# A change to a kernel

A Trainium2 kernel in Tile. Each change is traced through the code before it is run; then its result is given, and at the end why.

## The inputs

From the reference program:

~~~python
D_MODEL = 1024
BATCH = 1
SEQ = 512
DEPTH = 2
N_EVEN = (DEPTH + 1) // 2
N_ODD = DEPTH // 2
ATTN_HEADS = 4
QK_DIM = 64
V_DIM = 2 * QK_DIM
ATTN_WIDTH = ATTN_HEADS * V_DIM
Q_BLOCK = 128
LRU_WIDTH = D_MODEL // 2
LRU_HEADS = 4
LRU_HEAD_DIM = LRU_WIDTH // LRU_HEADS
CONV_WIDTH = 4
LRU_C = 8.0
LRU_MIN_RAD = 0.9
LRU_MAX_RAD = 0.999
Q_COLS = ATTN_HEADS * 2 * QK_DIM
K_COLS = ATTN_HEADS * 2 * QK_DIM
V_COLS = ATTN_WIDTH
IN_COLS = Q_COLS + K_COLS + V_COLS + 2 * LRU_WIDTH
MIX_WIDTH = ATTN_WIDTH + LRU_WIDTH
FOURIER_GROUPS = 4
FOURIER_GROUP_DIM = D_MODEL // FOURIER_GROUPS
D_FF = -(-8 * D_MODEL // (3 * 256)) * 256
EPS = 1e-6
kernel_name = 'hybrid_diffattn_rglru_fnet_encoder'
_drawn_inputs = setup_inputs
def setup_inputs(seed: int = 0) -> dict:
    key = jax.random.key(seed)
    ks = jax.random.split(key, 24)
    f32 = jnp.float32
    D = D_MODEL
    nrm = lambda k, shape, s: jax.random.normal(k, shape, f32) * s
    gain = lambda k, shape: 1.0 + 0.05 * jax.random.normal(k, shape, f32)
    rad2 = jax.random.uniform(ks[20], (N_EVEN, 2, LRU_WIDTH), f32,
                              LRU_MIN_RAD ** 2, LRU_MAX_RAD ** 2)
    a0 = jnp.sqrt(rad2)
    return {
        'x': jax.random.normal(ks[0], (BATCH, SEQ, D), f32),
        'ln_mix_pre': gain(ks[1], (DEPTH, D)),
        'ln_mix_post': gain(ks[2], (DEPTH, D)),
        'ln_ffn_pre': gain(ks[3], (DEPTH, D)),
        'ln_ffn_post': gain(ks[4], (DEPTH, D)),
        'w_in': nrm(ks[5], (N_EVEN, D, IN_COLS), D ** -0.5),
        'w_mix_out': nrm(ks[6], (N_EVEN, MIX_WIDTH, D), MIX_WIDTH ** -0.5),
        'lambda_q1': nrm(ks[7], (N_EVEN, QK_DIM), 0.1),
        'lambda_k1': nrm(ks[8], (N_EVEN, QK_DIM), 0.1),
        'lambda_q2': nrm(ks[9], (N_EVEN, QK_DIM), 0.1),
        'lambda_k2': nrm(ks[10], (N_EVEN, QK_DIM), 0.1),
        'attn_subln': gain(ks[11], (N_EVEN, V_DIM)),
        'conv_w': nrm(ks[12], (N_EVEN, CONV_WIDTH, LRU_WIDTH), CONV_WIDTH ** -0.5),
        'conv_b': nrm(ks[13], (N_EVEN, LRU_WIDTH), 0.01),
        'lru_w_a': nrm(ks[14], (N_EVEN, 2, LRU_HEADS, LRU_HEAD_DIM, LRU_HEAD_DIM), LRU_HEAD_DIM ** -0.5),
        'lru_b_a': nrm(ks[15], (N_EVEN, 2, LRU_WIDTH), 0.01),
        'lru_w_i': nrm(ks[16], (N_EVEN, 2, LRU_HEADS, LRU_HEAD_DIM, LRU_HEAD_DIM), LRU_HEAD_DIM ** -0.5),
        'lru_b_i': nrm(ks[17], (N_EVEN, 2, LRU_WIDTH), 0.01),
        'lru_lambda': jnp.log(a0) - jnp.log1p(-a0),
        'w_fourier_out': nrm(ks[18], (N_ODD, D, D), D ** -0.5),
        'w_ffn_gate': nrm(ks[19], (DEPTH, D, D_FF), D ** -0.5),
        'w_ffn_up': nrm(ks[21], (DEPTH, D, D_FF), D ** -0.5),
        'w_ffn_down': nrm(ks[22], (DEPTH, D_FF, D), D_FF ** -0.5),
    }
def setup_inputs(seed=0):
    import zlib
    import numpy as np
    out = dict(_drawn_inputs(seed))
    spreads = {}
    factors = {'lambda_q2': 5.371,
     'lambda_k2': 26.618,
     'lru_b_a': 51.938,
     'lru_b_i': 31.575,
     'lambda_q1': 64.0,
     'lambda_k1': 64.0}
    for name, (base, spread) in spreads.items():
        noise = np.random.default_rng([zlib.crc32(name.encode()), seed]).standard_normal(out[name].shape)
        drawn = base * np.exp(spread * noise) if base else spread * noise
        out[name] = __import__('jax').numpy.asarray(drawn.astype(out[name].dtype))
    for name, factor in factors.items():
        out[name] = (out[name] * factor).astype(out[name].dtype)
    return out
~~~

## The kernel

This version passes the check below. Lines that stand in the diff are not repeated here, as marked.

~~~python
import math
from contextlib import ExitStack
import numpy as np
import concourse.bass as bass
import concourse.tile as tile
from concourse import mybir
from concourse._compat import with_exitstack
from concourse.masks import make_identity
F32 = mybir.dt.float32
F32R = mybir.dt.float32r
AF = mybir.ActivationFunctionType
ALU = mybir.AluOpType
AX = mybir.AxisListType
P = 128
D = 1024
S = 512
NT = S // P
KD = D // P
DFF = 2816
NF = DFF // P
HEADS = 4
QK = 64
# ... lines 23 to 30 stand in the diff
    ctx: ExitStack,
    tc: tile.TileContext,
    x, ln_mix_pre, ln_mix_post, ln_ffn_pre, ln_ffn_post, w_in, w_mix_out,
    lambda_q1, lambda_k1, lambda_q2, lambda_k2, attn_subln, conv_w, conv_b,
    lru_w_a, lru_b_a, lru_w_i, lru_b_i, lru_lambda, w_fourier_out,
    w_ffn_gate, w_ffn_up, w_ffn_down, alibi, dft_pos, dft_ch,
    out,
):
    nc = tc.nc
    V, A, G, T = nc.vector, nc.scalar, nc.gpsimd, nc.tensor
    const = ctx.enter_context(tc.tile_pool(name="const", bufs=1))
# ... lines 42 to 59 stand in the diff
        return small.tile([P, n], F32, name=nm(name), tag=f"sm{n}")
    def f(ap):
        return ap.bitcast(F32)
    sets = {"name": None, "prev": [], "cur": []}
    def act(out_, in_, func, name, **kw):
        ins = A.activation(out_, in_, func, **kw)
        if sets["name"] != name:
            sets.update(name=name, prev=sets["cur"], cur=[])
        for b in sets["prev"]:
            tc.add_manual_dep(
                ins.ins, b.name,
                mybir.DependencyInfo(mybir.DependencyClass.NoSync, mybir.DependencyReason.DATA),
                reason="table order",
# ... lines 73 to 84 stand in the diff
        T.matmul(ps, lhsT=l[1], rhs=r[0], start=False, stop=stop)
    def gbc(ap, l, name, eng=G):
        g = gpool.tile([P, D], F32, name=nm(name), tag="g")
        eng.dma_start(g, ap[l:l + 1, :].broadcast_to([P, D]))
        return g
    xt = [xpool.tile([P, D], F32, name=f"x{t}", tag=f"x{t}") for t in range(NT)]
    def load_x(t):
# ... lines 92 to 109 stand in the diff
            units.append(unit_cols(w_ffn_gate[l], u * 256))
            units.append(unit_cols(w_ffn_up[l], u * 256))
        for u in range(NF // 2):
            units.append(unit_rows(w_ffn_down[l], u * 256))
    ffn_units(0)
    for u in range(4):
        units.append(unit_rows(w_fourier_out, u * 256))
    ffn_units(1)
    prepped = {}
    emitted = [0]
    consumed = [0]
    def prep_one():
        i = emitted[0]
        if i >= len(units):
            return
        emitted[0] += 1
        kind, ap = units[i]
        halves = []
        for h in range(2):
            raw = raws.tile([P, 1024], F32, name=nm("raw"), tag="raw")
            if kind == "c":
                nc.sync.dma_start(raw.rearrange("p (k c) -> p k c", c=256), ap[:, 4 * h:4 * h + 4, :])
            elif kind == "r":
                nc.sync.dma_start(raw, ap[:, h, :])
# ... lines 134 to 141 stand in the diff
    def next_unit(ahead=3):
        i = consumed[0]
        consumed[0] += 1
        while emitted[0] <= i + ahead and emitted[0] < len(units):
            prep_one()
        return prepped.pop(i)
    def wcol(unit, kt, c0, n):
        hi, lo = unit[kt // 4]
        o = (kt % 4) * 256 + c0
        return hi[:, o:o + n], lo[:, o:o + n]
    ident = const.tile([P, P], F32, name="ident")
    make_identity(nc, ident)
    mhalf = const.tile([P, 4], F32, name="mhalf")
    V.memset(mhalf, -0.5)
    def inv_sqrt(m):
        r = sm("r")
        G.tensor_tensor(out=r, in0=m, in1=mhalf[:, 0:1], op=ALU.pow)
        return r
    def inv_rms(ssa, ssb, n):
        m0, m = sm("m"), sm("m")
        V.tensor_scalar(out=m0, in0=ssa, scalar1=n * EPS, scalar2=None, op0=ALU.add)
        V.tensor_scalar(out=m, in0=ssb, scalar1=m0, scalar2=1.0 / n, op0=ALU.add, op1=ALU.mult)
        return inv_sqrt(m)
    def pre_stats(t, junk):
        ss = [sm("ss"), sm("ss")]
        for h in range(2):
            A.activation(junk[h], xt[t][:, h * S:(h + 1) * S], AF.Square, accum_out=ss[h])
        return inv_rms(ss[0], ss[1], D)
    hn = {}
    def new_hn():
        hn["hi"] = hpool.tile([P, KD, S], F32R, name=nm("hnhi"), tag="hnhi")
        hn["lo"] = hpool.tile([P, KD, S], F32R, name=nm("hnlo"), tag="hnlo")
    def hns(kt, c0=0, n=S):
# ... lines 175 to 181 stand in the diff
            V.scalar_tensor_tensor(out=xs_[h], in0=xt[t][:, sl], scalar=r, in1=g[:, sl], op0=ALU.mult, op1=ALU.mult)
        xn[t] = xs_
    def turn_x(t):
        for h, xh in enumerate(xn.pop(t)):
            pt = bank("pT")
            for k in range(4):
                T.transpose(pt[:, k * P:(k + 1) * P], xh[:, k * P:(k + 1) * P], ident)
            dst = slice(t * P, (t + 1) * P)
# ... lines 190 to 196 stand in the diff
        r = inv_rms(ss[0], ss[1], D)
        for h in range(2):
            sl = slice(h * S, (h + 1) * S)
# ... lines 200 to 206 stand in the diff
        ls = {}
        def w_of(i):
# ... lines 209 to 223 stand in the diff
        for t in range(NT):
            for h in range(2):
                for i in range(nk - tail, nk):
                    mm3(ps[t][h], [a[:, t * P:(t + 1) * P] for a in ls[i]],
                        [b[:, h * S:(h + 1) * S] for b in ws[i]], i == 0, i == nk - 1)
                if late and t >= 2 and h == 0:
                    late(t - 2)
            finish(t, ps[t])
        if late:
            deferred.extend((lambda: late(2), lambda: late(3)))
    deferred = []
    def col_tiles(unit_list, consume, halves):
        if halves:
            pss = [bank("pc") for _ in unit_list]
            for h in range(2):
                for (u, c), ps in zip(unit_list, pss):
                    for kt in range(KD):
                        mm3(ps[:, h * 256:(h + 1) * 256], wcol(u, kt, c, P), hns(kt, h * 256, 256), kt == 0, kt == KD - 1)
                    if deferred and (h == 1 or c == P):
                        deferred.pop(0)()
            for i, ps in enumerate(pss):
                consume(i, ps)
        else:
            for i, (u, c) in enumerate(unit_list):
                ps = bank("pc")
# ... lines 249 to 265 stand in the diff
    V.memset(vrows, 0.0)
    for name, ap in (
        ("cw", conv_w[0].rearrange("k (c p) -> (k c) p", p=P)),
        ("cb", conv_b[0].rearrange("(c p) -> c p", p=P)),
        ("ba", lru_b_a[0].rearrange("d (c p) -> (d c) p", p=P)),
        ("bi", lru_b_i[0].rearrange("d (c p) -> (d c) p", p=P)),
        ("lamv", lru_lambda[0].rearrange("d (c p) -> (d c) p", p=P)),
        ("subg", attn_subln[0].rearrange("(c p) -> c p", p=P)),
        ("g1", ln_mix_pre[1].rearrange("(c p) -> c p", p=P)),
    ):
        n = ap.shape[0]
        nc.sync.dma_start(vrows[row0:row0 + n, :], ap)
        vecs[name] = (row0, n)
        row0 += n
    lv = const.tile([P, 4, QK], F32, name="lv")
    for n, ap in enumerate((lambda_q1, lambda_k1, lambda_q2, lambda_k2)):
        nc.sync.dma_start(lv[:, n, :], ap[0:1, :].broadcast_to([P, QK]))
    uxr = [next_unit(), next_unit()]
    xc, xcs = [None] * 4, [None] * 4
    vcols = const.tile([P, P], F32, name="vcols")
    cw, cb, ba, bi, lamv, subg, g1 = (vcols[:, r:r + n] for r, n in vecs.values())
    def turn_vecs():
# ... lines 288 to 312 stand in the diff
        V.tensor_tensor(out=lj, in0=lv[:, 2 * m, :], in1=lv[:, 2 * m + 1, :], op=ALU.mult)
        V.reduce_sum(out=lam2[:, m:m + 1], in_=lj, axis=AX.X)
    elam = const.tile([P, 2], F32, name="elam")
    act(elam, lam2, AF.Exp, "exp")
    nlam = const.tile([P, 1], F32, name="nlam")
    V.scalar_tensor_tensor(out=nlam, in0=elam[:, 0:1], scalar=LAM_INIT, in1=elam[:, 1:2], op0=ALU.add, op1=ALU.subtract)
    V.tensor_scalar(out=nlam, in0=nlam, scalar1=-1.0, scalar2=None, op0=ALU.mult)
    subg2 = const.tile([P, 1], F32, name="subg2")
    V.tensor_scalar(out=subg2, in0=subg, scalar1=1.0 - LAM_INIT, scalar2=None, op0=ALU.mult)
    n8 = [const.tile([P, 8], F32, name=f"n8_{i}") for i in range(6)]
    V.tensor_scalar(out=n8[0], in0=lamv, scalar1=-1.0, scalar2=None, op0=ALU.mult)
    V.tensor_tensor(out=n8[1], in0=lamv, in1=n8[0], op=ALU.max)
    act(n8[2], n8[1], AF.Exp, "exp", scale=-1.0)
    V.tensor_scalar(out=n8[3], in0=n8[2], scalar1=2.0, scalar2=None, op0=ALU.add)
    V.reciprocal(n8[3], n8[3])
    V.tensor_tensor(out=n8[3], in0=n8[2], in1=n8[3], op=ALU.mult)
    V.tensor_tensor(out=n8[4], in0=n8[3], in1=n8[3], op=ALU.mult)
    V.memset(n8[5], 2.0 / 19.0)
    for k in (17, 15, 13, 11, 9, 7, 5, 3, 1):
        V.tensor_tensor(out=n8[5], in0=n8[5], in1=n8[4], op=ALU.mult)
        V.tensor_scalar(out=n8[5], in0=n8[5], scalar1=2.0 / k, scalar2=None, op0=ALU.add)
    V.tensor_tensor(out=n8[5], in0=n8[5], in1=n8[3], op=ALU.mult)
    V.tensor_scalar(out=n8[0], in0=n8[0], scalar1=0.0, scalar2=None, op0=ALU.max)
    V.tensor_tensor(out=n8[5], in0=n8[5], in1=n8[0], op=ALU.add)
    cl = const.tile([P, 8], F32, name="cl")
# ... lines 338 to 365 stand in the diff
        V.tensor_scalar(out=r, in0=th, scalar1=1.0, scalar2=None, op0=ALU.add)
        V.scalar_tensor_tensor(out=th, in0=th, scalar=2.0, in1=th, op0=ALU.add, op1=ALU.mult)
        lru_ac[d, c] = (r, th, ix)
    hsum = [None] * 4
    def lru_root(d, c):
        a_, q, ix = lru_ac[d, c]
        act(q, q, AF.Sqrt, "sqrt", scale=-1.0)
        G.tensor_tensor(out=ix, in0=ix, in1=q, op=ALU.mult)
    def lru_scan(d, c):
        a_, q, u = lru_ac.pop((d, c))
        if d == 0:
            V.tensor_tensor_scan(out=u, data0=a_, data1=u, initial=0.0, op0=ALU.mult, op1=ALU.add)
            hsum[c] = u
        else:
            V.tensor_tensor_scan(out=u[:, ::-1], data0=a_[:, ::-1], data1=u[:, ::-1], initial=0.0, op0=ALU.mult, op1=ALU.add)
# ... lines 381 to 556 stand in the diff
        V.scalar_tensor_tensor(out=lo, in0=xt[t], scalar=r, in1=f(hi), op0=ALU.mult, op1=ALU.subtract)
        xs[t] = (hi, lo)
    first = [True]
    def after0(t):
        if first[0]:
            first[0] = False
            new_hn()
        pre_norm_tok(t)
# ... lines 565 to 579 stand in the diff
        o = (kt * 2 + z) * 256 + c * P
        return [w[:, o:o + P] for w in chT]
    uts, ups = [None] * 8, {}
    def pos_dft(c, ks):
        if c not in ups:
            ups[c] = bank("put")
# ... lines 586 to 592 stand in the diff
    for c in range(6):
        pos_dft(c, (0, 1, 2))
    for c in range(6):
        pos_dft(c, (3,))
    for c in (6, 7):
        pos_dft(c, (0, 1, 2, 3))
    fT = [None] * 8
    for grp in range(4):
        ut = uts[2 * grp:2 * grp + 2]
        for i in range(2):
            pe, po = bank("pe"), bank("po")
            for kt in range(2):
# ... lines 605 to 626 stand in the diff
_INS = ['x', 'ln_mix_pre', 'ln_mix_post', 'ln_ffn_pre', 'ln_ffn_post', 'w_in', 'w_mix_out',
        'lambda_q1', 'lambda_k1', 'lambda_q2', 'lambda_k2', 'attn_subln', 'conv_w', 'conv_b',
        'lru_w_a', 'lru_b_a', 'lru_w_i', 'lru_b_i', 'lru_lambda', 'w_fourier_out',
        'w_ffn_gate', 'w_ffn_up', 'w_ffn_down']
_SQUEEZE = {'x', 'w_in', 'w_mix_out', 'lru_w_a', 'lru_w_i', 'w_fourier_out'}
def _parts(a):
    def r12(v):
        m, e = np.frexp(v)
        return np.ldexp(np.rint(m * 4096.0) / 4096.0, e)
    hi = r12(a)
    lo = r12(a - hi)
    return np.stack([hi, lo]).astype(np.float32)
def _constants():
    p = np.arange(P)[:, None]
    u = np.arange(896)[None, :]
    slopes = 2.0 ** (-8.0 * np.arange(1, HEADS + 1) / HEADS)
    alibi = (-math.sqrt(QK) * slopes[:, None, None] * np.abs(p - (u - 384))).astype(np.float32)
    s = np.arange(S)
    ang = 2.0 * np.pi * ((s[:, None] * s[None, :]) % S) / S
    pos = np.empty((S, S))
    pos[:, :256] = np.cos(ang[:, :256])
    pos[:, 256] = np.cos(ang[:, 256])
    pos[:, 257:] = np.sin(ang[:, 1:256])
    pos /= math.sqrt(S)
    c = np.arange(256)
    angc = 2.0 * np.pi * ((c[:, None] * c[None, :]) % 256) / 256
    chm = np.stack([np.cos(angc), np.sin(angc)]) / 16.0
    chm = chm.reshape(2, 2, P, 256).transpose(2, 1, 0, 3).reshape(P, 1024)
    return {'alibi': alibi, 'dft_pos': _parts(pos), 'dft_ch': _parts(chm)}
def kernel(**inputs):
    import concourse.bacc as _bacc
    import concourse.tile as _tile
    from concourse.bass_utils import run_bass_kernel_spmd as _run
    nc = _bacc.Bacc("TRN2", target_bir_lowering=False, num_devices=1)
    arrays, args = {}, []
    given = {}
    for name in _INS:
        a = np.ascontiguousarray(inputs[name])
        if name in _SQUEEZE:
            a = a.reshape(a.shape[1:])
        given[name] = a
    given.update(_constants())
    for name, a in given.items():
        arrays[f"in_{name}_dram"] = a
        args.append(nc.dram_tensor(f"in_{name}_dram", a.shape, mybir.dt.from_np(a.dtype), kind="ExternalInput").ap())
    args.append(nc.dram_tensor("out_0_dram", (S, D), F32, kind="ExternalOutput").ap())
    with _tile.TileContext(nc) as tc:
        encoder_kernel(tc, *args)
    r = _run(nc, [arrays], core_ids=[0])
    return r.results[0]["out_0_dram"].reshape(1, S, D)
~~~

## The check

Each version is built for the chip and then run in the instruction-level simulator with its race detector on. The run must end, and the outputs must be finite and agree with the reference within bounds. A version can fail by a data race, a semaphore race, a deadlock, NaN or inf, wrong values, a read of memory that it has not written, or a refusal by the build. The simulator fills memory that was never written with NaN and refuses most reads of bytes that still belong to an earlier tile. Tile gives a tile its slot at its first write; tiles of one tag take their slots in the order in which the code first writes them, while other ready work may be reordered; a deadlock over slots is found when the kernel is built. The race detector takes semaphore waits and drains, with what follows from them, as order. Queue order serves between TensorE's matmuls and transposes, except in the row-tile case below; on another engine it does not order a compute instruction's write after an earlier compute instruction's read, whatever the distance. It also counts as data races, when nothing orders them, two engines on one PSUM bank and 32-partition quadrant, reads included; two matmuls from different row tiles of one tiling mode into one bank and quadrant; and two Pool instructions in which different Q7 cores both read or both write the same 16 partitions, the cores being counted from each operand's start partition. A wait on an engine's compute instruction covers its earlier compute instructions. Most reads of SBUF or PSUM bytes last written under another tensor's name are refused, padding included.

## Change 1, to the kernel above

~~~diff
--- before.py
+++ after.py
@@ -23,8 +23,7 @@
 EPS = 1e-6
 LAM_INIT = 0.2
 LRU_C = 8.0
-NSLOT = 33
-NW4 = 16
+NTILE = 33
 NRAW = 3
 @with_exitstack
 def encoder_kernel(
@@ -42,18 +41,19 @@
     xpool = ctx.enter_context(tc.tile_pool(name="xpool", bufs=1))
     hpool = ctx.enter_context(tc.tile_pool(name="hpool", bufs=1))
     gpool = ctx.enter_context(tc.tile_pool(name="gpool", bufs=2))
-    opool = ctx.enter_context(tc.tile_pool(name="opool", bufs=3))
     raws = ctx.enter_context(tc.tile_pool(name="raws", bufs=NRAW))
-    w4 = ctx.enter_context(tc.tile_pool(name="w4", bufs=NW4))
-    slots = ctx.enter_context(tc.tile_pool(name="slots", bufs=NSLOT))
+    tiles = ctx.enter_context(tc.tile_pool(name="tiles", bufs=NTILE))
     small = ctx.enter_context(tc.tile_pool(name="small", bufs=8))
     psum = ctx.enter_context(tc.tile_pool(name="psum", bufs=8, space=bass.MemoryType.PSUM))
     uid = [0]
     def nm(s):
         uid[0] += 1
         return f"{s}_{uid[0]}"
-    def slot(name, dtype=F32):
-        return slots.tile([P, S], dtype, name=nm(name), tag="s")
+    def tile1k(name, dtype=F32):
+        return tiles.tile([P, 1024], dtype, name=nm(name), tag="t")
+    def pair(name, dtype=F32):
+        t_ = tile1k(name, dtype)
+        return t_[:, 0:S], t_[:, S:2 * S]
     def bank(name):
         return psum.tile([P, S], F32, name=nm(name), tag="ps")
     def sm(name, n=1):
@@ -73,12 +73,9 @@
             )
         sets["cur"].append(ins.ins)
         return ins
-    def split(hi, lo, src, hi_eng="act"):
-        if hi_eng == "act":
-            A.copy(hi, src)
-        else:
-            V.tensor_copy(hi, src)
-        V.tensor_tensor(out=lo, in0=src, in1=f(hi), op=ALU.subtract)
+    def split(hi, lo, src, lo_eng=V):
+        A.copy(hi, src)
+        lo_eng.tensor_tensor(out=lo, in0=src, in1=f(hi), op=ALU.subtract)
     def mm3(ps, l, r, start, stop):
         T.matmul(ps, lhsT=l[0], rhs=r[0], start=start, stop=False)
         T.matmul(ps, lhsT=l[0], rhs=r[1], start=False, stop=False)
@@ -92,18 +89,17 @@
         nc.sync.dma_start(xt[t], x[t * P:(t + 1) * P, :])
     load_x(0)
     g_pre0 = gbc(ln_mix_pre, 0, "gpre", nc.sync)
-    load_x(1)
     units = []
     def unit_cols(ap, c0):
         return ("c", ap[:, c0:c0 + 256].rearrange("(kt p) f -> p kt f", p=P))
     def unit_rows(ap, r0):
         return ("r", ap[r0:r0 + 256, :].rearrange("(kt p) f -> p kt f", p=P))
-    for u in (6, 7, 4, 5, "lru", 0, 2, 1, 3, 8, 9):
+    for u in (4, 5, 6, 7, "lru", 0, 2, 1, 3, 8, 9):
         if u == "lru":
             units.append(("l", None))
         else:
             units.append(unit_cols(w_in, u * 256))
-    for u in (0, 2, 1, 3):
+    for u in (0, 2, 3, 1):
         units.append(unit_rows(w_mix_out, u * 256))
     def ffn_units(l):
         for u in range(NF // 2):
@@ -134,8 +130,7 @@
             else:
                 nc.sync.dma_start(raw.rearrange("p (dh j) -> p dh j", j=P),
                                   (lru_w_a, lru_w_i)[h].rearrange("d h i j -> i (d h) j"))
-            hi = w4.tile([P, 1024], F32R, name=nm("whi"), tag="w4")
-            lo = w4.tile([P, 1024], F32R, name=nm("wlo"), tag="w4")
+            hi, lo = tile1k("whi", F32R), tile1k("wlo", F32R)
             split(hi, lo, raw)
             halves.append((hi, lo))
         prepped[i] = halves
@@ -175,7 +170,7 @@
         return hn["hi"][:, kt, c0:c0 + n], hn["lo"][:, kt, c0:c0 + n]
     xn = {}
     def pre_norm(t, g):
-        xs_ = [slot("xn"), slot("xn")]
+        xs_ = pair("xn")
         r = pre_stats(t, xs_)
         for h in range(2):
             sl = slice(h * S, (h + 1) * S)
@@ -190,7 +185,7 @@
             pv = pt.rearrange("p (k c) -> p k c", c=P)
             split(hn["hi"][:, h * 4:h * 4 + 4, dst], hn["lo"][:, h * 4:h * 4 + 4, dst], pv)
     def post_norm(t, ps, g):
-        ys = [slot("y"), slot("y")]
+        ys = pair("y")
         ss = [sm("ss"), sm("ss")]
         for h in range(2):
             A.activation(ys[h], ps[h], AF.Square, accum_out=ss[h])
@@ -200,7 +195,7 @@
             y = ys[h]
             V.scalar_tensor_tensor(out=y, in0=ps[h], scalar=r, in1=g[:, sl], op0=ALU.mult, op1=ALU.mult)
             (G, V)[h].tensor_tensor(out=xt[t][:, sl], in0=xt[t][:, sl], in1=y, op=ALU.add)
-    def proj_tok(ks, lhs, tail, finish, late=None, hook=None):
+    def proj_tok(ks, lhs, chunk, tail, finish, late=None, hook=None):
         ps = [[bank("pj"), bank("pj")] for _ in range(NT)]
         nk = len(ks)
         ws = {}
@@ -209,15 +204,17 @@
             if i not in ws:
                 ws[i], ws[i + 1] = next_unit(3 if i + 2 < nk else 2)
             return ws[i]
-        for i in range(nk - tail):
-            w = w_of(i)
-            l = lhs(ks[i])
+        for i0 in range(0, nk - tail, chunk):
             for t in range(NT):
-                for h in range(2):
-                    mm3(ps[t][h], [a[:, t * P:(t + 1) * P] for a in l],
-                        [b[:, h * S:(h + 1) * S] for b in w], i == 0, False)
+                for i in range(i0, i0 + chunk):
+                    w = w_of(i)
+                    if i not in ls:
+                        ls[i] = lhs(ks[i])
+                    for h in range(2):
+                        mm3(ps[t][h], [a[:, t * P:(t + 1) * P] for a in ls[i]],
+                            [b[:, h * S:(h + 1) * S] for b in w], i == 0, False)
             if hook:
-                hook(i)
+                hook(i0)
         for i in range(nk - tail, nk):
             w_of(i)
             ls[i] = lhs(ks[i])
@@ -249,17 +246,34 @@
                 for kt in range(KD):
                     mm3(ps, wcol(u, kt, c, P), hns(kt), kt == 0, kt == KD - 1)
                 consume(i, ps)
+    vs = []
+    def make_v(t):
+        ps = bank("pv")
+        for j in range(2):
+            for kt in range(KD):
+                mm3(ps[:, j * 256:(j + 1) * 256], hns(kt, t * P, P), wcol(uv[j], kt, 0, 256), kt == 0, kt == KD - 1)
+        hl = pair("v", F32R)
+        split(*hl, ps)
+        vs.append(hl)
     new_hn()
-    for t in range(2):
+    pre_norm(0, g_pre0)
+    turn_x(0)
+    prep_one()
+    load_x(1)
+    pre_norm(1, g_pre0)
+    prep_one()
+    load_x(2)
+    load_x(3)
+    uv = [next_unit(0), next_unit(0)]
+    make_v(0)
+    turn_x(1)
+    for t in range(2, NT):
         pre_norm(t, g_pre0)
-        turn_x(t)
+    make_v(1)
     prep_one()
     for t in range(2, NT):
-        load_x(t)
-    prep_one()
-    for t in range(2, NT):
-        pre_norm(t, g_pre0)
-        deferred.append(lambda t=t: turn_x(t))
+        turn_x(t)
+        make_v(t)
     vecs = {}
     row0 = 0
     vrows = const.tile([P, P], F32, name="vrows")
@@ -288,25 +302,21 @@
         pvec = bank("pvec")
         T.transpose(pvec[:, 0:P], vrows, ident)
         V.tensor_copy(vcols, pvec[:, 0:P])
-    deferred.append(turn_vecs)
-    vs = []
-    def make_v(t):
-        ps = bank("pv")
-        for j in range(2):
-            for kt in range(KD):
-                mm3(ps[:, j * 256:(j + 1) * 256], hns(kt, t * P, P), wcol(uv[j], kt, 0, 256), kt == 0, kt == KD - 1)
-        hi, lo = slot("vhi", F32R), slot("vlo", F32R)
-        split(hi, lo, ps)
-        vs.append((hi, lo))
     def take_xr(c, ps):
-        y = slot("xc")
+        y = tile1k("xc")[:, 0:S]
         A.activation(y, ps, AF.Identity, bias=cb[:, c:c + 1], scale=cw[:, 8 + c:9 + c])
         for k, (o, i_) in ((0, (slice(2, S), slice(0, S - 2))), (1, (slice(1, S), slice(0, S - 1))), (3, (slice(0, S - 1), slice(1, S)))):
             V.scalar_tensor_tensor(out=y[:, o], in0=ps[:, i_], scalar=cw[:, k * 4 + c:k * 4 + c + 1], in1=y[:, o], op0=ALU.mult, op1=ALU.add)
-        hi, lo = slot("xchi", F32R), slot("xclo", F32R)
-        split(hi, lo, y)
-        xc[c], xcs[c] = y, (hi, lo)
-    col_tiles([(uxr[0], 0), (uxr[0], P), (uxr[1], 0), (uxr[1], P)], take_xr, True)
+        xc[c], xcs[c] = y, pair("xcs", F32R)
+        split(*xcs[c], y)
+    def make_xr(c):
+        ps = bank("pxr")
+        for kt in range(KD):
+            mm3(ps, wcol(uxr[c // 2], kt, (c % 2) * P, P), hns(kt), kt == 0, kt == KD - 1)
+        take_xr(c, ps)
+    turn_vecs()
+    make_xr(0)
+    make_xr(1)
     lam2 = const.tile([P, 2], F32, name="lam2")
     lj = const.tile([P, QK], F32, name="lj")
     for m in range(2):
@@ -338,28 +348,26 @@
     clh = const.tile([P, 8], F32, name="clh")
     V.tensor_scalar(out=cl, in0=n8[5], scalar1=-LRU_C, scalar2=None, op0=ALU.mult)
     V.tensor_scalar(out=clh, in0=cl, scalar1=0.5, scalar2=None, op0=ALU.mult)
-    uv = [next_unit(), next_unit()]
-    make_v(0)
-    make_v(1)
     ulru = next_unit()
     gates = {}
-    for c in range(4):
+    def make_gates(c):
         for d in range(2):
-            g2 = []
-            for a_, b_ in ((0, ba), (1, bi)):
+            g2 = pair("gate")
+            for n, b_ in enumerate((ba, bi)):
                 ps = bank("pg")
                 o = (d * 4 + c) * P
-                mm3(ps, [w[:, o:o + P] for w in ulru[a_]], xcs[c], True, True)
-                y = slot("gate")
-                act(y, ps, AF.Sigmoid, "sigmoid", bias=b_[:, d * 4 + c:d * 4 + c + 1])
-                g2.append(y)
+                mm3(ps, [w[:, o:o + P] for w in ulru[n]], xcs[c], True, True)
+                act(g2[n], ps, AF.Sigmoid, "sigmoid", bias=b_[:, d * 4 + c:d * 4 + c + 1])
             G.tensor_tensor(out=g2[1], in0=g2[1], in1=xc[c], op=ALU.mult)
             gates[d, c] = g2
     lru_ac = {}
+    thp = {}
     def lru_decay(d, c):
         r, ix = gates[d, c]
+        if d == 0:
+            thp[c] = pair("th")
         j = d * 4 + c
-        th = slot("th")
+        th = thp[c][d]
         act(th, r, AF.Tanh, "exp", scale=clh[:, j:j + 1])
         act(r, r, AF.Exp, "exp", scale=cl[:, j:j + 1])
         V.scalar_tensor_tensor(out=th, in0=r, scalar=1.0, in1=th, op0=ALU.add, op1=ALU.mult)
@@ -381,176 +389,183 @@
             G.tensor_tensor(out=hsum[c], in0=hsum[c], in1=u, op=ALU.add)
     qks = {}
     bias = {}
-    attn_units = {}
-    def proj_qk(h):
-        b = w4.tile([P, 1024], F32, name=nm("bias"), tag="w4")
-        G.dma_start(b[:, 0:896], alibi[h])
-        bias[h] = b
-        if h % 2 == 0:
-            attn_units[h] = attn_units[h + 1] = (next_unit(), next_unit())
-        qk = []
-        for u in attn_units[h]:
-            ps = bank("pqk")
-            for kt in range(KD):
-                mm3(ps, wcol(u, kt, (h % 2) * P, P), hns(kt), kt == 0, kt == KD - 1)
-                if kt == KD // 2 - 1:
-                    yield
-            hi, lo = slot("qkhi", F32R), slot("qklo", F32R)
-            split(hi, lo, ps)
-            qk.append((hi, lo))
-            qks[h] = qk
-            yield
+    def proj_qk(h0):
+        qh = {}
+        for z in range(2):
+            u = next_unit(2)
+            for h in (h0, h0 + 1):
+                if z == 0:
+                    bias[h] = tile1k("bias")
+                    G.dma_start(bias[h][:, 0:896], alibi[h])
+                ps = bank("pqk")
+                for kt in range(KD):
+                    mm3(ps, wcol(u, kt, (h - h0) * P, P), hns(kt), kt == 0, kt == KD - 1)
+                    if kt == KD // 2 - 1:
+                        yield
+                qh[z, h] = pair("qk", F32R)
+                split(*qh[z, h], ps)
+                if z == 1:
+                    qks[h] = (qh[0, h], qh[1, h])
+                yield
     probs = {}
+    sums = {}
     def scores(h, t):
         q_, k_ = qks[h]
-        pr, sums = [], sm("sums", 2)
+        pr = pair("p")
+        if t == 0:
+            sums[h] = sm("sums", 8)
+        s_ = sums[h]
         for m in range(2):
             sl = slice(m * QK, (m + 1) * QK)
             ps = bank("psc")
             mm3(ps, [a[sl, t * P:(t + 1) * P] for a in q_], [a[sl, :] for a in k_], True, True)
-            p_ = slot("p")
             mx = sm("mx")
-            V.tensor_tensor_reduce(out=p_, in0=ps, in1=bias[h][:, 384 - t * P:384 - t * P + S],
+            V.tensor_tensor_reduce(out=pr[m], in0=ps, in1=bias[h][:, 384 - t * P:384 - t * P + S],
                                    op0=ALU.add, op1=ALU.max, scale=1.0 / math.sqrt(QK), scalar=-3.0e38, accum_out=mx)
             V.tensor_scalar(out=mx, in0=mx, scalar1=-1.0, scalar2=None, op0=ALU.mult)
-            act(p_, p_, AF.Exp, "exp", bias=mx, accum_out=sums[:, m:m + 1])
-            pr.append(p_)
-        V.reciprocal(sums, sums)
+            act(pr[m], pr[m], AF.Exp, "exp", bias=mx, accum_out=s_[:, m * NT + t:m * NT + t + 1])
         c1 = sm("c1")
-        V.tensor_tensor(out=c1, in0=sums[:, 1:2], in1=nlam, op=ALU.mult)
-        A.activation(pr[1], pr[1], AF.Copy, scale=c1)
-        V.scalar_tensor_tensor(out=pr[0], in0=pr[0], scalar=sums[:, 0:1], in1=pr[1], op0=ALU.mult, op1=ALU.add)
+        V.reciprocal(c1, s_[:, NT + t:NT + t + 1])
+        V.scalar_tensor_tensor(out=c1, in0=c1, scalar=nlam, in1=s_[:, t:t + 1], op0=ALU.mult, op1=ALU.mult)
+        V.scalar_tensor_tensor(out=pr[0], in0=pr[1], scalar=c1, in1=pr[0], op0=ALU.mult, op1=ALU.add)
         probs[h, t] = pr[0]
-    aTs = {}
+    aT = {}
     def turn(h, t):
         a_ = probs.pop((h, t))
+        if t % 2 == 0:
+            aT[h] = [tile1k("aT", F32R).rearrange("p (k q) -> p k q", q=2 * P) for _ in range(2)]
         pT = bank("paT")
         for kt in range(4):
             T.transpose(pT[:, kt * P:(kt + 1) * P], a_[:, kt * P:(kt + 1) * P], ident)
-        hi, lo = slot("aThi", F32R), slot("aTlo", F32R)
-        split(hi, lo, pT)
-        aTs[h, t] = (hi, lo)
+        split(*[a[:, :, (t % 2) * P:(t % 2 + 1) * P] for a in aT[h]], pT.rearrange("p (k q) -> p k q", q=P))
+    poT, oT, pos_, on = {}, {}, {}, {}
+    def av(h, j):
+        if j == 0:
+            poT[h] = bank("poT")
+        for kt in range(4):
+            mm3(poT[h][:, j * 256:(j + 1) * 256], [b[:, h * P:(h + 1) * P] for b in vs[kt]], [a[:, kt, :] for a in aT[h]], kt == 0, kt == 3)
+        if j == 1:
+            oT[h] = pair("oT")
+            A.copy(oT[h][0], poT[h])
+    def norm_o(h):
+        po = bank("po")
+        for t in range(NT):
+            T.transpose(po[:, t * P:(t + 1) * P], oT[h][0][:, t * P:(t + 1) * P], ident)
+        o = oT[h][1]
+        A.activation(o, po, AF.Square)
+        m = sm("m4", 4)
+        V.reduce_sum(out=m, in_=o.rearrange("p (t d) -> p t d", d=P), axis=AX.X)
+        s2 = sm("s2", 4)
+        V.scalar_tensor_tensor(out=s2, in0=sums[h][:, 0:NT], scalar=P * EPS, in1=sums[h][:, 0:NT], op0=ALU.mult, op1=ALU.mult)
+        V.tensor_tensor(out=m, in0=m, in1=s2, op=ALU.add)
+        V.tensor_scalar(out=m, in0=m, scalar1=1.0 / P, scalar2=None, op0=ALU.mult)
+        r = sm("r4", 4)
+        G.tensor_tensor(out=r, in0=m, in1=mhalf, op=ALU.pow)
+        for t in range(NT):
+            A.activation(o[:, t * P:(t + 1) * P], po[:, t * P:(t + 1) * P], AF.Copy, scale=r[:, t:t + 1])
+        on[h] = o
     mixT = [None] * 8
-    oT = {}
-    def av(h, t):
-        a_ = aTs.pop((h, t))
-        ps = bank("pav")[:, 0:P]
-        for kt in range(4):
-            mm3(ps, [b[:, kt * P:(kt + 1) * P] for b in a_], [b[:, h * P:(h + 1) * P] for b in vs[kt]], kt == 0, kt == 3)
-        o = opool.tile([P, 2 * P], F32, name=nm("o"), tag="o")
-        ss, m = sm("ss"), sm("m")
-        A.activation(o[:, P:2 * P], ps, AF.Square, accum_out=ss)
-        V.tensor_scalar(out=m, in0=ss, scalar1=1.0 / P, scalar2=EPS, op0=ALU.mult, op1=ALU.add)
-        A.activation(o[:, 0:P], ps, AF.Copy, scale=inv_sqrt(m))
-        oT[h, t] = o
-    poT = {}
-    def turn_o(h, t):
-        if t == 0:
-            poT[h] = bank("poT")
-        pT = poT[h]
-        T.transpose(pT[:, t * P:(t + 1) * P], oT.pop((h, t))[:, 0:P], ident)
-        if t == NT - 1:
-            hi, lo = slot("mxhi", F32R), slot("mxlo", F32R)
-            A.activation(hi, pT, AF.Copy, scale=subg2)
-            V.scalar_tensor_tensor(out=lo, in0=pT, scalar=subg2, in1=f(hi), op0=ALU.mult, op1=ALU.subtract)
-            mixT[h] = (hi, lo)
-    def take_yg(c, ps):
-        y = slot("gelu")
-        act(y, ps, AF.Gelu_apprx_tanh, "gelu")
-        V.tensor_tensor(out=y, in0=y, in1=hsum[c], op=ALU.mult)
-        hi, lo = slot("mxhi", F32R), slot("mxlo", F32R)
-        split(hi, lo, y)
-        mixT[4 + c] = (hi, lo)
-    def proj_yg(cs):
-        for c in cs:
+    def turn_o(h):
+        pT = bank("pmT")
+        for t in range(NT):
+            T.transpose(pT[:, t * P:(t + 1) * P], on[h][:, t * P:(t + 1) * P], ident)
+        hi, lo = mixT[h] = pair("mx", F32R)
+        A.activation(hi, pT, AF.Copy, scale=subg2)
+        V.scalar_tensor_tensor(out=lo, in0=pT, scalar=subg2, in1=f(hi), op0=ALU.mult, op1=ALU.subtract)
+    yg = [None] * 4
+    ygp = [None] * 2
+    def proj_yg():
+        for c in range(4):
             if c % 2 == 0:
-                attn_units["yg"] = next_unit()
+                u = next_unit(2)
+                ygp[c // 2] = pair("yg")
             ps = bank("pyg")
             for kt in range(KD):
-                mm3(ps, wcol(attn_units["yg"], kt, (c % 2) * P, P), hns(kt), kt == 0, kt == KD - 1)
+                mm3(ps, wcol(u, kt, (c % 2) * P, P), hns(kt), kt == 0, kt == KD - 1)
                 if kt == KD // 2 - 1:
                     yield
+            if c < 3:
+                A.copy(ygp[c // 2][c % 2], ps)
+                ps = ygp[c // 2][c % 2]
             yg[c] = ps
             yield
-    yg = {}
+    def take_yg(c):
+        y = ygp[c // 2][c % 2]
+        act(y, yg[c], AF.Gelu_apprx_tanh, "gelu")
+        V.tensor_tensor(out=y, in0=y, in1=hsum[c], op=ALU.mult)
+        mixT[4 + c] = pair("mx", F32R)
+        split(*mixT[4 + c], y)
+    fill = proj_qk(0)
+    make_xr(2)
+    make_gates(0)
+    make_xr(3)
+    make_gates(1)
+    next(fill)
+    make_gates(2)
+    next(fill)
+    make_gates(3)
     lru = [(d, c) for c in range(4) for d in range(2)]
     for dc in lru:
         lru_decay(*dc)
-    make_v(2)
-    make_v(3)
-    for _ in proj_qk(0):
+    for _ in fill:
         pass
     for dc in lru:
         lru_root(*dc)
     steps = [(h, t) for h in range(HEADS) for t in range(NT)]
-    for i in range(len(steps) + 4):
-        if i < len(steps):
-            h, t = steps[i]
-            if t == 0:
-                fill = proj_qk(h + 1) if h + 1 < HEADS else proj_yg((0, 1))
-            scores(h, t)
-            next(fill)
-            if h + 1 == HEADS and t == NT - 1:
-                fill = proj_yg((2, 3))
-        else:
+    n = len(steps)
+    for i in range(n + 5):
+        if i < n:
+            scores(*steps[i])
+            if i % 8 == 0:
+                fill = proj_qk(2) if i == 0 else proj_yg()
             next(fill)
         if 2 * i < len(lru):
             lru_scan(*lru[2 * i])
             lru_scan(*lru[2 * i + 1])
-        if 0 <= i - 1 < len(steps):
+        if 0 <= i - 1 < n:
             turn(*steps[i - 1])
-        if 0 <= i - 2 < len(steps):
-            av(*steps[i - 2])
-        if 0 <= i - 4:
-            turn_o(*steps[i - 4])
-        if i == len(steps):
-            take_yg(0, yg[0])
-            take_yg(1, yg[1])
-    take_yg(2, yg[2])
-    take_yg(3, yg[3])
-    def take_yg(c, ps):
-        y = slot("gelu")
-        act(y, ps, AF.Gelu_apprx_tanh, "gelu")
-        V.tensor_tensor(out=y, in0=y, in1=hsum[c], op=ALU.mult)
-        hi, lo = slot("mxhi", F32R), slot("mxlo", F32R)
-        split(hi, lo, y)
-        mixT[4 + c] = (hi, lo)
+        if 0 <= i - 2 < n and steps[i - 2][1] % 2:
+            av(steps[i - 2][0], steps[i - 2][1] // 2)
+        if 0 <= i - 3 < n and steps[i - 3][1] == NT - 1:
+            norm_o(steps[i - 3][0])
+        if 0 <= i - 5 < n and steps[i - 5][1] == NT - 1:
+            turn_o(steps[i - 5][0])
+        if i == n:
+            for c in range(4):
+                take_yg(c)
     def ffn(l, after, hook=None):
         gated = [None] * NF
-        sig = {}
         def consume(i, ps, u):
             fc = 2 * u + (i % 2)
             if i < 2:
-                y = slot("sig")
-                act(y, ps, AF.Silu, "silu")
-                sig[fc] = y
+                if i == 0:
+                    gated[fc], gated[fc + 1] = pair("gated")
+                act(gated[fc], ps, AF.Silu, "silu")
             else:
-                y = sig.pop(fc)
-                V.tensor_tensor(out=y, in0=y, in1=ps, op=ALU.mult)
-                gated[fc] = y
+                V.tensor_tensor(out=gated[fc], in0=gated[fc], in1=ps, op=ALU.mult)
         for u in range(NF // 2):
             ug = next_unit(3 if u else 1)
             uu = next_unit(3 if u else 0)
             col_tiles([(ug, 0), (ug, P), (uu, 0), (uu, P)], lambda i, ps, u=u: consume(i, ps, u), u == 0)
         g = gbc(ln_ffn_post, l, "gpost")
         def lhs(k):
-            hi, lo = slot("ghi", F32R), slot("glo", F32R)
-            split(hi, lo, gated[k])
-            return hi, lo
+            hl = pair("gs", F32R)
+            split(*hl, gated[k])
+            return hl
         def finish(t, ps):
             post_norm(t, ps, g)
             after(t)
-        proj_tok(range(NF), lhs, 4, finish, hook=hook)
+        proj_tok(range(NF), lhs, 2, 4, finish, hook=hook)
     g_post0 = gbc(ln_mix_post, 0, "gpost")
     g_fpre0 = gbc(ln_ffn_pre, 0, "gpre")
     new_hn()
     def fin0(t, ps):
         post_norm(t, ps, g_post0)
         pre_norm(t, g_fpre0)
-    proj_tok((0, 1, 4, 5, 2, 3, 6, 7), lambda k: mixT[k], 4, fin0, turn_x)
+    proj_tok((0, 1, 4, 5, 6, 7, 2, 3), lambda k: mixT[k], 4, 4, fin0, turn_x)
     xs = [None] * NT
     def pre_norm_tok(t):
-        r = pre_stats(t, [slot("junk"), slot("junk")])
+        r = pre_stats(t, pair("junk"))
         hi = hn["hi"][:, 2 * t:2 * t + 2, :].rearrange("p a b -> p (a b)")
         lo = hn["lo"][:, 2 * t:2 * t + 2, :].rearrange("p a b -> p (a b)")
         A.activation(hi, xt[t], AF.Copy, scale=r)
@@ -565,15 +580,15 @@
     posT = []
     def load_dft(i):
         if 8 <= i < 12:
-            k = i - 8
-            hi, lo = slot("poshi", F32R), slot("poslo", F32R)
-            G.dma_start(hi, dft_pos[0, k * P:(k + 1) * P, :])
-            G.dma_start(lo, dft_pos[1, k * P:(k + 1) * P, :])
-            posT.append((hi, lo))
+            for k in (i - 8, i - 7):
+                hi, lo = pair("pos", F32R)
+                G.dma_start(hi, dft_pos[0, k * P:(k + 1) * P, :])
+                G.dma_start(lo, dft_pos[1, k * P:(k + 1) * P, :])
+                posT.append((hi, lo))
     ffn(0, after0, load_dft)
     chT = []
     for n in range(2):
-        w = w4.tile([P, 1024], F32R, name=nm("ch"), tag="w4")
+        w = tile1k("ch", F32R)
         G.dma_start(w, dft_ch[n])
         chT.append(w)
     def ch(kt, z, c):
@@ -586,7 +601,7 @@
         for k in ks:
             mm3(ups[c], [a[:, c * P:(c + 1) * P] for a in xs[k]], posT[k], k == 0, k == 3)
         if ks[-1] == 3:
-            hi, lo = slot("uhi", F32R), slot("ulo", F32R)
+            hi, lo = pair("u", F32R)
             A.activation(hi, ups[c], AF.Copy, scale=g1[:, c:c + 1])
             V.scalar_tensor_tensor(out=lo, in0=ups[c], scalar=g1[:, c:c + 1], in1=f(hi), op0=ALU.mult, op1=ALU.subtract)
             uts[c] = (hi, lo)
@@ -605,22 +620,20 @@
                 mm3(pe[:, 0:258], ch(kt, 0, i), [a[:, 0:258] for a in ut[kt]], kt == 0, kt == 1)
             for kt in range(2):
                 mm3(po[:, 0:256], ch(kt, 1, i), [a[:, 256:512] for a in ut[kt]], kt == 0, kt == 1)
-            e = slot("e")
+            e, y = pair("e")
             A.copy(e[:, 0:258], pe[:, 0:258])
-            y = slot("fy")
             V.tensor_copy(y[:, 0:257:256], e[:, 0:257:256])
             V.tensor_tensor(out=y[:, 1:256], in0=e[:, 1:256], in1=po[:, 1:256], op=ALU.subtract)
             V.tensor_tensor(out=y[:, 511:256:-1], in0=e[:, 1:256], in1=po[:, 1:256], op=ALU.add)
-            hi, lo = slot("fhi", F32R), slot("flo", F32R)
-            split(hi, lo, y)
-            fT[2 * grp + i] = (hi, lo)
+            fT[2 * grp + i] = pair("f", F32R)
+            split(*fT[2 * grp + i], y)
     g_post1 = gbc(ln_mix_post, 1, "gpost")
     g_fpre1 = gbc(ln_ffn_pre, 1, "gpre")
     new_hn()
     def fin1(t, ps):
         post_norm(t, ps, g_post1)
         pre_norm(t, g_fpre1)
-    proj_tok(range(8), lambda k: fT[k], 4, fin1, turn_x)
+    proj_tok(range(8), lambda k: fT[k], 4, 4, fin1, turn_x)
     def after1(t):
         nc.sync.dma_start(out[t * P:(t + 1) * P, :], xt[t])
     ffn(1, after1)
~~~

### Trace

1. The hunks in order, facts only.
- Constants and pools: `slots` (33 x 2 KiB), `w4` (16 x 4 KiB) and `opool` (3 x 1 KiB) become `tiles`, with 33 x 4 KiB in the one tag "t". `pair` gives two 2 KiB halves of a tile.
- `split`: `hi` is always made on ScalarE.
- Units: order 4,5,6,7,lru,0,2,1,3,8,9, then mix rows 0,2,3,1.
- `prep_one`, `pre_norm` and `post_norm`: their tiles now come from tag "t".
- `proj_tok`: a `chunk` loop, with t outside i.
- Start: `make_v` runs first, `load_x` is moved, and `turn_vecs` is called directly.
- `make_xr`, `make_gates` and `thp`: pairs.
- Attention: `proj_qk(h0)`, `sums` [P,8], `aT` [P,4,256] keyed by head, `av(h, j)` into `poT[h]`, `norm_o`, `turn_o(h)` and new yg code.
- Loop: new offsets for norm_o and turn_o.
- FFN, dft and fourier: pairs, and `load_dft` at hooks 8 and 10.

2. Does SBUF fit? The removed pools held 66 + 64 + 3 = 133 KiB and the new one holds 132 KiB. Tags sm4 and sm8 add a few hundred bytes and sm2 goes. The sum does not grow by even 1 KiB.

3. Do the unit indices match their users? `uv = [next_unit(0), next_unit(0)]` pops indices 0 and 1, which are columns 1024..1535, the V block. `uxr` takes 6 and 7, `ulru` is index 4, and `proj_qk(0)` takes 0 then 2, q then k. `proj_qk(2)` takes 1 then 3, and yg takes 8 and 9. Mix rows 0,2,3,1 against ks (0,1,4,5,6,7,2,3) agree: unit 2 is k=4,5, unit 3 is 6,7 and unit 1 is 2,3.

4. Are `vcols` written before use? `turn_vecs()` stands before `make_xr(0)`, whose `take_xr` reads `cb` and `cw`. The `lam2` and `n8` code comes after it. Order in code holds.

5. Slot count at the start. After `uxr`: v 4 and units 2..6 20, so 24. `make_xr(0)` and `make_xr(1)` give 28. Unit 2 then frees 4 and `ulru` emits index 7, so 28 again. `make_xr(2)` gives 30 and `make_gates(0)` peaks at 32, then 30. `make_xr(3)` frees unit 3 through its matmuls and ends at 28. After `make_gates(3)` and four `th` tiles there are v 4, units 5..7 12, gates 8, th 4, bias 1, qk 1 = 30. The rest of `fill` gives bias and qk, 32. Unit 5 goes and index 8 comes, 32. The first z=1 qk makes 33 exactly, and the next follows the release of unit 6. It fits.

6. Slot count in the loop. The roots free the four `th` tiles, leaving 26. At i=0: p 27, index 9 31, bias[2] 32, scan 31. At i=1: p 32, qk 33, scan 32; the transposes of `turn(0,0)` free p and two `aT` tiles make 33. At i=2 the code order wants a 34th for p(0,2). Can something be freed without it? `lru_scan` of c=2 and c=3 need no new tile and each frees one gate tile, and the transposes of `turn(0,1)` need only a PSUM bank and free p(0,1). That work is ready, so no cycle follows. At i=4 bias[0] and head 0's two qk tiles are already free, so index 10 reaches 31. At i=5, qk, the new `aT` and `oT` stay within 33 once the p tile and head 0's `aT` are released. No slot cycle appears.

7. Scores arithmetic. c1 = 1/s2, times nlam, times s1, then p2*c1 + p1 is s1 times the wanted difference. `norm_o` adds P*EPS*s1², divides by P and takes the power -0.5, so the factor s1 cancels. The Pool `pow` works on [P,4] SBUF operands, with no PSUM touched.

8. The `aT` lifetime. `turn` has `if t % 2 == 0: aT[h] = [tile1k("aT", F32R)...]`, and writes only `a[:, :, (t % 2) * P:(t % 2 + 1) * P]`. The loop runs `turn(*steps[i - 1])` before `av(steps[i - 2][0], steps[i - 2][1] // 2)`. By hand:
- i=1: `turn(0,0)` makes tiles A and writes columns 0..127 of each 256 block.
- i=2: `turn(0,1)` writes columns 128..255 of A; i-2=0 has t=0, so no av.
- i=3: `turn(0,2)` rebinds `aT[0]` to new tiles B and writes columns 0..127. Then i-2=1 has t=1, so `av(0, 0)` runs.

Which tiles does `av(0, 0)` read? `[a[:, kt, :] for a in aT[h]]` looks up `aT[0]` at the call, so it reads B, all 256 columns of each block.

9. Who has written columns 128..255 of B? Only `turn(0,3)`, called at i=4. Tile orders accesses by the trace: this read comes before that write in code, so the write waits for the read, and the matmul is never made to wait for it. No older handle is kept, since `aT` is keyed by head alone. Tiles A are never read by `av`.

10. Is the case confined? For j=1, at i=5, `turn(1,0)` rebinds `aT[1]`, another key, so `av(0,1)` reads B with both halves written. At i=7 `turn(1,2)` again precedes `av(1,0)`, and likewise for heads 2 and 3. So the j=0 call of every head reads a half-filled tile.

11. What do those bytes hold? Far more than 33 tiles of tag "t" have been written by i=3, so B sits in reused slots, and columns 128..255 still belong to an earlier tile. The simulator refuses such a read. Even without the refusal, query tile 2 would stand where tile 0 belongs.

12. Remaining places. In `av` both column halves of `poT[h]` open with start. The first group closes before the second opens, so clearing the bank's bits harms nothing, as the Trainium skill's PSUM page says only bits are cleared. yg c=3 holds one bank until `take_yg`. `load_dft` fires at i0 = 8 and 10, giving k = 0..3. `proj_tok` with chunk 2 over 18 and chunk 4 over 4 divides evenly.

13. Weighing. The slot pressure at i=2 is the only earlier risk, and ready scans and transposes relieve it. The read in step 8 happens on every schedule, at the first `av`. The forecast is a refused read of bytes of `aT` that this tile has not written.

Verdict before the run: it reads memory that it has not written, or goes out of bounds (chance of passing: 3 in 100).

### Result

The version read memory that it had not written, or went out of bounds.

~~~text
RuntimeError: Attempt to read data for sbuf tensor aT_190_1181 (id: 168) accessed memory that's potentially conflicting with
  - p_164_1048 (line 53, id: 151)
~~~

## Trying a fix

Step 8 found it, and steps 9 to 11 carry it on: `aT_190_1181` is a tile of B, read by `av(0, 0)`; `p_164_1048` is the earlier owner of its slot. Calling `av` before `turn` supplies the full pair A, without keeping both pairs live.

~~~diff
--- before.py
+++ after.py
@@ -523,8 +523,8 @@
             lru_scan(*lru[2 * i])
             lru_scan(*lru[2 * i + 1])
+        if 0 <= i - 2 < n and steps[i - 2][1] % 2:
+            av(steps[i - 2][0], steps[i - 2][1] // 2)
         if 0 <= i - 1 < n:
             turn(*steps[i - 1])
-        if 0 <= i - 2 < n and steps[i - 2][1] % 2:
-            av(steps[i - 2][0], steps[i - 2][1] // 2)
         if 0 <= i - 3 < n and steps[i - 3][1] == NT - 1:
             norm_o(steps[i - 3][0])
~~~

At i=3 `av(0, 0)` now reads A, whose halves were written at i=1 and i=2, before `turn(0, 2)` rebinds the key; at i=5 `av(0, 1)` reads the full B. The same holds for every head. A's slots can go to B, so the count stays within 33, though i=2 and i=3 rely on scans and transposes running ahead. A later fault hidden so far, in `norm_o` or the FFN, is the main risk. Chance of passing: 83 in 100.

The patched version passed the check.

The run confirms that the order of the two calls was the fault and that no other refusal stands behind it; the patched version was not run on a chip. The patch cures the fault and keeps the shared pairs. It gives up only the place of `turn` ahead of `av` in code. Keying `aT` by head and `t // 2` is another place to mend, at the price of two pairs live for a while; no run tested that.

## Why change 1 failed

A handle looked up in a dict names whatever the last rebinding in code order left there, and Tile orders a read only after writes that stand before it. The check refuses most reads of bytes last written under another tensor's name; that rule is the check's own, while the wrong binding comes from the code. Before the change `aTs[h, t]` had one key for each step, so no later `turn` could replace it.

A chip would be harmed too (not run). By the code, output columns for query tile 0 would be computed from tile 2, and those for tile 1 from stale bytes. The first pair would never be read by `av`.

The trace in hindsight. The forecast was right. Step 8 decided it, by resolving `aT[h]` at the call; steps 9 and 10 hold and confined it to j=0 of each head. The recount gives 24, 28, 30, 32 and 33 tiles at the places step 5 names, and 31 at i=4 as step 6 says. Step 11's claim that the bytes still belong to an earlier tile is confirmed by the message. The patched version keeps the pools and the loop's offsets, so its pass settles the slot doubt of step 6 for its own order, as well as the unit order of step 3 and the scaling of step 7 within the check's bounds.

To carry over. When a change merges per-step tiles into one shared by several steps and keyed more coarsely, run the software-pipelined loop by hand and check which tile the key names at each consumer's call, and whether every column it reads has been written.
